# A change to a kernel

A Trainium2 kernel in raw Bass. Each change is traced through the code before it is run; then its result is given, and at the end why.

## The inputs

From the reference program:

~~~python
D_MODEL = 1024
BATCH = 1
SEQ = 512
DEPTH = 2
GRID_W = 64
CTX_LEN = 256
N_EVEN = (DEPTH + 1) // 2
N_ODD = DEPTH // 2
EPS = 1e-6
ML_HEADS = 4
ML_DK = 64
ML_DV = 128
ML_CHUNK = 64
SC_WIDTH = D_MODEL // 2
CONV_K = 3
HYB_SIZES = (ML_HEADS * ML_DK, ML_HEADS * ML_DK, ML_HEADS * ML_DV, ML_HEADS * ML_DV, 4 * ML_HEADS, SC_WIDTH, SC_WIDTH, SC_WIDTH)
HYB_IN = sum(HYB_SIZES)
HYB_OUT = ML_HEADS * ML_DV + SC_WIDTH
ATT_HEADS = 16
KV_HEADS = 4
HEAD_DIM = 64
ATT_IN = (ATT_HEADS + 2 * KV_HEADS) * HEAD_DIM
Q_BLOCK = 128
ROPE_THETA = 10000.0
MLP_HIDDEN = 4 * D_MODEL
MEM_LEN = 256
ROPE_THETA_2 = 500000.0
MLA_HEADS = 8
MLA_NOPE = 64
MLA_ROPE = 32
MLA_V = 64
MLA_Q_LORA = 384
MLA_KV_LORA = 256
DIFF_HEADS = 8
DIFF_D = 64
DIFF_ROT = DIFF_D // 4
MEM_HEADS = 4
MEM_HD = 128
N_BRANCH = 3
D_FF = 4 * D_MODEL
DEEPNORM_ALPHA = (2 * DEPTH) ** 0.25
DEEPNORM_BETA = (8 * DEPTH) ** -0.25
LN_EPS = 1e-5
MLA_OUT = MLA_HEADS * MLA_V
DIFF_QK = DIFF_HEADS * 2 * DIFF_D
def setup_inputs(seed=0):
    out = dict(first_inputs(seed))
    for name, value in second_inputs(seed + 1).items():
        if name != "x":
            out[name + "_2"] = value
    return out
def setup_inputs(seed=0):
    import zlib
    import numpy as np
    out = dict(_drawn_inputs(seed))
    spreads = {}
    factors = {'mlstm_norm_g': 5.931,
     'q_norm_g': 8.0,
     'k_norm_g': 8.0,
     'b_gate_2': 8.0,
     'mla_q_norm_2': 8.0,
     'mla_kv_norm_2': 8.0,
     'mla_w_uq_2': 3.527,
     'diff_lambda_2': 5.394,
     'diff_subln_2': 8.0}
    for name, (base, spread) in spreads.items():
        noise = np.random.default_rng([zlib.crc32(name.encode()), seed]).standard_normal(out[name].shape)
        drawn = base * np.exp(spread * noise) if base else spread * noise
        out[name] = __import__('jax').numpy.asarray(drawn.astype(out[name].dtype))
    for name, factor in factors.items():
        out[name] = (out[name] * factor).astype(out[name].dtype)
    return out
~~~

## The kernel

This version passes the check below. Parts that the changes do not touch are left out, as marked.

~~~python
from contextlib import ExitStack, contextmanager
import concourse.bass as bass
from concourse import mybir
F32, F32R, I32 = mybir.dt.float32, mybir.dt.float32r, mybir.dt.int32
ACT, ALU, AXX, AXXY = mybir.ActivationFunctionType, mybir.AluOpType, mybir.AxisListType.X, mybir.AxisListType.XY
P = 128
D, KT = 1024, 8
CTX, SEQ = 256, 512
TOK = CTX + SEQ
HALF = TOK // 2
X0 = CTX
EPS, LN_EPS = 1e-6, 1e-5
ML_HEADS, ML_DV = 4, 128
ALPHA = (2 * 2) ** 0.25
# ... lines 15 to 20 left out
X_SEGS = ((X0, SEQ),)
# ... lines 22 to 26 left out
    def next(self, n=1):
        self.k += n
        return self.base + self.k
# ... lines 30 to 37 left out
        self.output_done, self.roots_done, self.diag_ready, self.scaled = Count(), Count(), Count(), Count()
    def per_layer(self, engine):
        if engine == "pe":
            return [(self.exps_done, 48), (self.combined, 64), (self.low_ready, 16), (self.raw_done, 40),
                    (self.operands_ready, 16), (self.values_ready, 16), (self.output_done, 8), (self.diag_ready, 8)]
        if engine == "act":
            return [(self.maxima_ready, 48), (self.turned_ready, 24), (self.scaled, 8)]
        return [(self.scored, 96), (self.exps_done, 48), (self.high_done, 128), (self.raw_done, 40),
                (self.output_done, 8), (self.roots_done, 8)]
class Tiles:
    def __init__(self, done, entered, free=None):
        self.done, self.entered, self.free = done, entered, free
        self.at, self.count, self.uses = 0, Count(), [Count() for _ in range(4)]
    def take(self, pe):
        b = self.at % 4
        self.at += 1
        pe.wait_ge(self.free[b], self.uses[b].next())
        return b
    def look(self, eng):
        b = self.at % 4
        self.at += 1
        eng.wait_ge(self.done, self.count.next())
        return b
    def skip(self, n=1):
        self.at += n
        self.count.next(n)
@contextmanager
def repeat(eng, trips, tiles, n_tiles, counts=(), chain=None):
# ... lines 66 to 74 left out
    tiles.at = 0
# ... lines 76 to 87 left out
    tiles.at = 0
    for (c, s), (b, k) in zip(pairs, starts):
        c.base, c.k = b, k + trips * s
def build(nc, a, out, n_blocks, extra):
    with ExitStack() as ctx:
# ... lines 93 to 96 left out
        psum = ctx.enter_context(nc.psum_tensor("psum", [P, 8, 512], F32))
        X = sb("X", [P, KT, TOK])
        Hh, Hl = sb("Hh", [P, KT, TOK], F32R), sb("Hl", [P, KT, TOK], F32R)
# ... lines 100 to 102 left out
        M = sb("M", [P, 4096])
# ... lines 104 to 108 left out
        diag = sb("diag", [P, 4, P], F32R)
        S0, S1 = sb("S0", [P, 512]), sb("S1", [P, 512])
        tab = sb("tab", [P, 4 * SEQ])
        const = sb("const", [P, CONST_COLS])
        ident, ones, bones, rot0, rot1, rot2 = (const[:, i * P:(i + 1) * P] for i in range(6))
# ... lines 114 to 116 left out
        lvec = sb("lvec", [P, NLVEC])
        mod = sb("mod", [P, 12, KT, 2])
        sc = sb("sc", [P, 64])
# ... lines 120 to 130 left out
        tile_done = sem("tile_done")
        bank_free = [sem(f"bank_free{b}") for b in range(4)]
        acc_done, acc_free = sem("acc_done"), sem("acc_free")
        handed, hand_free = sem("handed"), sem("hand_free")
        v_chain, a_chain = sem("v_chain"), sem("a_chain")
        for_pe, for_act = sem("for_pe"), sem("for_act")
        loaded, layer_loaded, stored = sem("loaded"), sem("layer_loaded"), sem("stored")
# ... lines 138 to 141 left out
        x_final, loops_entered = sem("x_final"), sem("loops_entered")
# ... lines 143 to 146 left out
        output_done, roots_done, diag_ready, scaled = sem("output_done"), sem("roots_done"), sem("diag_ready"), sem("scaled")
        keys_scaled = sem("keys_scaled")
        spread_done = sem("spread_done")
# ... lines 150 to 154 left out
        def _(sp):
# ... lines 156 to 169 left out
            def load_weights(i, s):
                sp.wait_ge(w_low, 2 * i + s + 1)
                sp.dma_start(raw[:, s], a["wstream"][2 * i + s, :, :]).then_inc(w_landed[s], 16)
            staged = ADA_FIRST
            for n in range(2, 28):
                while staged < ADA_BLOCKS and staged - ADA_FIRST - ADA_SLOTS < 4 * (n - 2):
                    if staged >= ADA_FIRST + ADA_SLOTS:
                        sp.wait_ge(*ada_read[staged - ADA_SLOTS])
                    s = staged % ADA_SLOTS
                    sp.dma_start(stage[:, s], a["ada"][staged, :, :]).then_inc(stage_landed[s], 16)
                    staged += 1
                load_weights(n // 2, n % 2)
            assert staged == ADA_BLOCKS
# ... lines 183 to 191 stand in the diff
            with pool.Fori(0, n_blocks // 2) as i:
                for s in range(2):
                    pool.wait_ge(w_high, 2 * i + s + 1)
                    for q in range(4):
                        c = slice(q * WORDS // 4, (q + 1) * WORDS // 4)
                        last = pool.tensor_tensor(Wl[:, s, c], raw[:, s, c], Wh[:, s, c].bitcast(F32), ALU.subtract)
                    last.then_inc(w_low, 1)
        act_program(nc, block, names, n_blocks, extra)
        dve_program(nc, block, names, a, out)
VEC, LVEC = {}, {}
# ... lines 202 to 205 left out
    at = 0
# ... lines 207 to 210 left out
NVEC, NLVEC = VEC[None], LVEC[None]
# ... lines 212 to 222 left out
    return (P * j, n, P * j) if d == "f" else (0, P * (j + 1), P * j)
def latent_scratch(v):
# ... lines 225 to 238 stand in the diff
PI_BELOW = 3.1415925
ROUND = 1.5 * 2 ** 23
def act_program(nc, block, v, n_blocks, extra):
    X, M, hand, raw, Wh, psum, vec, lvec, sc, tab = (v[n] for n in ("X", "M", "hand", "raw", "Wh", "psum", "vec", "lvec", "sc", "tab"))
    S0, S1, D32 = v["S0"], v["S1"], v["D32"]
    handed, hand_free, a_chain, for_act = v["handed"], v["hand_free"], v["a_chain"], v["for_act"]
    @block.scalar
    def _(act):
        tiles = Tiles(v["tile_done"], v["loops_entered"])
        blocks, landed = [0], [Count(), Count()]
        slots, given, wants, own = [0], Count(), Count(), Count()
        p_slot, pv = [0], Count()
        def next_weights():
            s = blocks[0] % 2
            blocks[0] += 1
            act.wait_ge(v["w_landed"][s], landed[s].next(16))
            act.activation(Wh[:, s], raw[:, s], ACT.Copy).then_inc(v["w_high"], 1)
        def give(src, func, n, p=slice(0, P), pieces=None, **kw):
            s = slots[0] % 2
            slots[0] += 1
            act.wait_ge(hand_free, given.next())
            if pieces is None:
                pieces = ((slice(0, n), src, kw),)
            for cols, one, k in pieces:
                last = act.activation(hand[p, s, cols], one, func, **k)
            last.then_inc(handed, 1)
        def from_bank(b, n, func, p=slice(0, P), **kw):
            give(psum[p, b, 0:n], func, n, p, **kw)
        def loop(trips, n_tiles, n_blocks, n_hand, n_wants, n_pv=0, more=()):
            assert n_blocks % 2 == 0 and n_hand % 2 == 0
            counts = [(landed[0], 8 * n_blocks), (landed[1], 8 * n_blocks), (given, n_hand), (wants, n_wants), (pv, n_pv)]
            return repeat(act, trips, tiles, n_tiles, counts + list(more))
        def used(n=1):
            for _ in range(n):
                b = tiles.look(act)
            next_weights()
            return b
# ... lines 276 to 282 left out
        def squares(k, segs):
            for t0, n in segs:
                give(X[:, k, t0:t0 + n], ACT.Square, n)
# ... lines 286 to 297 stand in the diff
            scaled, _ = norm_scratch(v, at)
            for k in range(KT):
                act.wait_ge(for_act, wants.next())
                for lo, hi, c in SPANS[2 - len(segs):]:
# ... lines 302 to 320 stand in the diff
                for m in range(KT):
# ... lines 322 to 328 stand in the diff
            tiles.skip(4 * keys_per)
            if ahead:
                ahead()
            for kt in range(nk):
# ... lines 333 to 337 left out
                act.activation(psum[:, b, :], psum[:, b, :], ACT.Exp, scale=scale).then_inc(handed, 1)
        def sums(*copies):
            act.wait_ge(v["acc_done"], pv.base + (pv.k + 2))
            for dst, src in copies:
                last = act.activation(S0[dst, :], src, ACT.Copy)
# ... lines 343 to 407 left out
        mlp(ALL_SEGS, squared=True)
        shifted_rms(ALL_SEGS, 1, 0)
        diff_counts = DiffCounts()
        attention_act(act, v, tiles, next_weights, diff_counts)
        act.wait_ge(for_act, wants.next())
        act.dma_start(M[:, 0:512].bitcast(I32), v["a"]["pos"]).then_inc(v["layer_loaded"], 16)
        for m in range(KT):
            used()
            updated_squares(m, X_SEGS)
            if m in SINE_TILES:
                t = SINE_TILES.index(m) ^ 1
                act.wait_ge(for_act, wants.next())
                act.activation(tab[:, t * SEQ:(t + 1) * SEQ], v["stage"][:, t // 2, 0:SEQ], ACT.Sin).then_inc(v["sines"], 1)
        shifted_rms(X_SEGS, 1, 1)
        act.wait_ge(for_act, wants.next())
        act.dma_start(M[:, 0:2048].rearrange("p (k t) -> p k t", t=CTX),
                      v["a"]["memT"].rearrange("(k p) t -> p k t", p=P)).then_inc(v["layer_loaded"], 16)
# ... lines 425 to 437 stand in the diff
        for m in range(0, KT, 2 if paired else 1):
            bs = []
            for j in range(2 if paired else 1):
                b = used()
                from_bank(b, SEQ, ACT.Sigmoid, bias=lvec[:, LVEC["b_gate"] + i * KT + m + j:LVEC["b_gate"] + i * KT + m + j + 1])
            used(2 if paired else 1)
    kv, kv_sq, q_sq, _, _, _ = latent_scratch(v)
    act.wait_ge(v["layer_loaded"], 64 + 16 * l)
    def latent_queries(t):
# ... lines 447 to 449 left out
        act.activation(q_sq[t], psum[:, b, :], ACT.Square).then_inc(v["handed"], 1)
# ... lines 451 to 457 left out
    from_bank(tiles.look(act), 4, ACT.Sqrt, scale=1.0 / 256, bias=sc[:, 60:61])
# ... lines 459 to 469 left out
    with loop(2, 18, 6, 0, 0, 4):
        for _ in range(2):
            used()
            used()
            used()
# ... lines 475 to 486 stand in the diff
    k32, k2 = v["tab"][:, 0:TOK], v["tab"][:, TOK:2 * TOK]
    M = v["M"]
    q_raw, q_sq = ([M[:, (t + j) * SEQ:(t + j + 1) * SEQ] for j in range(2)] for t in (2, 4))
    v_raw = M[:, 6 * SEQ:6 * SEQ + TOK]
# ... lines 491 to 496 left out
def attention_act(act, v, tiles, next_weights, counts):
    psum, vec = v["psum"], v["vec"]
    Gh, Ph, Kh, Qh, Vh = (v[n] for n in ("Gh", "Ph", "Kh", "Qh", "Vh"))
    exp, k32, k2, q_raw, q_sq, v_raw, neg, bias, total, roots, root_q = attention_views(v)
    def exps(g, u):
        act.wait_ge(v["maxima_ready"], counts.maxima_ready.next())
        t, qt = u // 4, u % 4
# ... lines 504 to 507 left out
    def high_weights(u):
        for i in range(3):
            b = tiles.look(act)
            act.activation(key_rows(Gh, Ph, i, u % 4), psum[:, b, :].rearrange("p (k q) -> p k q", q=P),
                           ACT.Copy).then_inc(v["high_done"], 1)
# ... lines 513 to 559 left out
        more = g < 3
# ... lines 561 to 598 left out
def latent_act(act, v, tiles, from_bank, next_weights, counts):
    psum, X, stage, soft, S0 = (v[n] for n in ("psum", "X", "stage", "soft", "S0"))
    root_q = latent_scratch(v)[4]
    Hh, Gh, Kh, Qh, Vh = (v[n] for n in ("Hh", "Gh", "Kh", "Qh", "Vh"))
    def exps(n):
        s, j = n % 3, n % 2
        act.wait_ge(v["maxima_ready"], counts.maxima_ready.next())
        for c in range(2):
            last = act.activation(stage[:, s, c * SEQ:(c + 1) * SEQ], psum[:, 4 + 2 * j + c, :], ACT.Exp,
                                  scale=root_q[:, 2 * j + c:2 * j + c + 1], bias=soft[:, 4 * j + c:4 * j + c + 1], accum_out=soft[:, 4 * j + 2 + c:4 * j + 3 + c])
        last.then_inc(v["exps_done"], 1)
    def raw_queries():
        b = tiles.look(act)
        act.activation(S0[0:96, :], psum[0:96, b, :], ACT.Copy, scale=96 ** -0.5).then_inc(v["raw_done"], 1)
    def keys_and_raw_values(head):
        b = tiles.look(act)
# ... lines 615 to 620 stand in the diff
    def high_values():
        b = tiles.look(act)
        act.activation(Vh[:, 0:4, :], psum[:, b, :].rearrange("p (a d) -> p a d", d=P), ACT.Copy).then_inc(v["high_done"], 1)
    def high_weights(qt):
        b = tiles.look(act)
        act.activation(Hh[:, qt // 2:KT:2, qt % 2 * P:(qt % 2 + 1) * P], psum[:, b, :].rearrange("p (a q) -> p a q", q=P),
                       ACT.Copy).then_inc(v["high_done"], 1)
    def high_output(head):
        b = tiles.look(act)
        rows = slice(64 * (head % 2), 64 * (head % 2) + 64)
        act.activation(Gh[rows, head // 2, X0:TOK], psum[64:128, b, :], ACT.Copy).then_inc(v["high_done"], 1)
    raw_queries()
    from_bank(tiles.look(act), 4, ACT.Sqrt, scale=1.0 / 384, bias=v["sc"][:, 60:61])
# ... lines 634 to 640 stand in the diff
        exps(2 * h + 1)
        if more:
            raw_queries()
        if before:
            high_output(h - 1)
        if more:
# ... lines 647 to 658 stand in the diff
    Hh, Gh, Kh, Qh, Vh = (v[n] for n in ("Hh", "Gh", "Kh", "Qh", "Vh"))
    def halves(x):
        return x.rearrange("p (a t) -> p a t", t=CTX)
    def exps(n):
        s, j = n % 3, n % 2
        act.wait_ge(v["maxima_ready"], counts.maxima_ready.next())
        for c in range(2):
            last = act.activation(stage[:, s, c * SEQ:(c + 1) * SEQ], psum[:, 4 + 2 * j + c, :], ACT.Exp,
                                  bias=soft[:, 4 * j + c:4 * j + c + 1], accum_out=soft[:, 4 * j + 2 + c:4 * j + 3 + c])
        last.then_inc(v["exps_done"], 1)
    def take_raw(c, scale=1.0):
        b = tiles.look(act)
        act.activation(X[:, 2 * c:2 * c + 2, 0:CTX], halves(psum[:, b, :]), ACT.Copy, scale=scale).then_inc(v["raw_done"], 1)
        next_weights()
    def high_weights(qt):
        b = tiles.look(act)
        act.activation(Hh[:, qt // 2:KT:2, qt % 2 * P:(qt % 2 + 1) * P], psum[:, b, :].rearrange("p (a q) -> p a q", q=P),
                       ACT.Copy).then_inc(v["high_done"], 1)
# ... lines 677 to 699 left out
        more, before = h < 7, h > 0
# ... lines 701 to 730 left out
def pe_program(nc, block, v, n_blocks):
    Hh, Hl, Gh, Gl, Wh, Wl = (v[n] for n in ("Hh", "Hl", "Gh", "Gl", "Wh", "Wl"))
    Ph, Pl, Qh, Ql, Kh, Kl, Vh, Vl = (v[n] for n in ("Ph", "Pl", "Qh", "Ql", "Kh", "Kl", "Vh", "Vl"))
    psum, S0, S1, M, tab, diag, onesr = (v[n] for n in ("psum", "S0", "S1", "M", "tab", "diag", "onesr"))
    ones, bones, ident, rot0, rot1, rot2 = (v[n] for n in ("ones", "bones", "ident", "rot0", "rot1", "rot2"))
    @block.tensor
    def _(pe):
        tiles = Tiles(v["tile_done"], v["loops_entered"], v["bank_free"])
        n_block, low, ready, acc = [0], Count(2), Count(), Count()
        p_slot = [0]
        def weights(width=P):
# ... lines 742 to 745 left out
        def loop(trips, n_tiles, n_blocks, n_ready, n_acc=0, more=()):
            return repeat(pe, trips, tiles, n_tiles, [(low, n_blocks), (ready, n_ready), (acc, n_acc)] + list(more))
        def wait_ready(n=1):
            pe.wait_ge(v["for_pe"], ready.next(n))
# ... lines 750 to 760 left out
            mm.then_inc(v["tile_done"], 1)
        def project_tokens(w, cols, act_tile, token_tiles, ks=range(KT)):
# ... lines 763 to 768 left out
            mm.then_inc(v["tile_done"], 1)
        def project_first(ws, segs):
            banks = [[tiles.take(pe) for _ in segs] for _ in ws]
            for k in range(KT):
                wait_ready()
                for w, bs in zip(ws, banks):
                    for b, (t0, n) in zip(bs, segs):
                        mm = mm3(psum[:, b, 0:n], (w[0][:, k, :], w[1][:, k, :]),
                                 (Hh[:, k, t0:t0 + n], Hl[:, k, t0:t0 + n]), k == 0, k == KT - 1)
                        if k == KT - 1:
                            mm.then_inc(v["tile_done"], 1)
        def exact(dst_rows, n, lhsT, rhs):
# ... lines 781 to 790 stand in the diff
            tt = 0
            for S, (_, n) in zip((S0, S1), segs):
# ... lines 793 to 795 left out
            mm.then_inc(v["tile_done"], 1)
            _, diags = norm_scratch(v, at)
# ... lines 798 to 809 stand in the diff
                w = weights()
                for t0, width in segs:
                    project(w, slice(0, P), H, t0, width)
            with loop(3, 16 * n, 16, KT * n):
                back(segs)
                for m in range(KT):
# ... lines 816 to 822 stand in the diff
                for c in range(keys_per):
                    b = tiles.take(pe)
                    pe.matmul(psum[:, b, 0:width], Qh[rows, qb * P:(qb + 1) * P], Kh[rows, c * width:(c + 1) * width],
                              start=True, stop=True).then_inc(v["tile_done"], 1)
# ... lines 827 to 834 left out
                          stop=True).then_inc(v["tile_done"], 1)
# ... lines 836 to 879 left out
                    mm.then_inc(v["tile_done"], 1)
# ... lines 881 to 887 left out
            mm.then_inc(v["tile_done"], 1)
# ... lines 889 to 905 left out
            mm.then_inc(v["tile_done"], 1)
# ... lines 907 to 946 left out
                            True, True).then_inc(v["tile_done"], 1)
# ... lines 948 to 970 left out
        diff_counts = DiffCounts()
        attention_pe(pe, v, tiles, weights, project, project_first, mm3, exact, diff_counts)
        wait_ready()
        for m in range(KT):
            w = weights()
            project(w, slice(0, P), G, X0, SEQ)
        rms_stats(X_SEGS)
# ... lines 978 to 993 stand in the diff
            wait_ready()
            pe.matmul(psum[:, 5, :], ones, kv_diag, start=True, stop=True).then_inc(v["spread_done"], 1)
            project(weights(), slice(0, P), H, X0, SEQ)
            wait_ready()
            exact(P, 2, ones[0:64, :], v["sc"][0:64, 16:18])
# ... lines 999 to 1005 stand in the diff
            with loop(2, 18, 6, 2 * 4, 2):
                for _ in range(2):
                    w = weights()
# ... lines 1009 to 1014 left out
                    attend(slice(0, P), 2, 1, (4, 5))
            branch(2, (weights, project, wait_ready), H, G, True)
# ... lines 1017 to 1024 stand in the diff
    H, G, Ph, Pl = (v["Hh"], v["Hl"]), (v["Gh"], v["Gl"]), v["Ph"], v["Pl"]
    Qh, Ql, Kh, Kl, Vh, Vl = (v[n] for n in ("Qh", "Ql", "Kh", "Kl", "Vh", "Vl"))
    exp, k32, k2, q_raw, q_sq, v_raw = attention_views(v)[:6]
# ... lines 1028 to 1051 left out
            mm.then_inc(v["tile_done"], 1)
# ... lines 1053 to 1062 left out
        mm.then_inc(v["tile_done"], 1)
# ... lines 1064 to 1069 left out
    def square_sums(t):
        b = tiles.take(pe)
        pe.wait_ge(v["raw_done"], counts.raw_done.next(3 if t == 0 else 1))
        at = 0
        if t == 0:
            for tt in range(6):
                pe.matmul(psum[:, b, at:at + 1], k2[:, tt * P:(tt + 1) * P], bones[:, 0:1], start=True, stop=True)
                at += 1
        for qt in range(4):
            mm = pe.matmul(psum[:, b, at:at + 2], q_sq[t][:, qt * P:(qt + 1) * P], bones[:, 0:P:64], start=True, stop=True)
            at += 2
        mm.then_inc(v["tile_done"], 1)
# ... lines 1082 to 1097 left out
            mm.then_inc(v["tile_done"], 1)
# ... lines 1099 to 1109 left out
        more = g < 3
# ... lines 1111 to 1144 left out
    psum, X, stage, S0, ident, rot1 = (v[n] for n in ("psum", "X", "stage", "S0", "ident", "rot1"))
    Hh, Hl, Qh, Ql, Kh, Kl, Vh, Vl = (v[n] for n in ("Hh", "Hl", "Qh", "Ql", "Kh", "Kl", "Vh", "Vl"))
# ... lines 1147 to 1161 left out
        mm.then_inc(v["tile_done"], 1)
# ... lines 1163 to 1171 left out
        mm.then_inc(v["tile_done"], 1)
    def turned_values(head):
        b = tiles.take(pe)
        for tt in range(4):
            mm = pe.transpose(psum[:, b, tt * P:(tt + 1) * P], X[:, 4 + 2 * (head % 2) + tt // 2, tt % 2 * P:(tt % 2 + 1) * P], ident)
        mm.then_inc(v["tile_done"], 1)
# ... lines 1178 to 1184 left out
            mm.then_inc(v["tile_done"], 1)
# ... lines 1186 to 1192 left out
        mm.then_inc(v["tile_done"], 1)
# ... lines 1194 to 1198 left out
        more, before = h < 7, h > 0
# ... lines 1200 to 1216 left out
    psum, X, stage, S1, hand = (v[n] for n in ("psum", "X", "stage", "S1", "hand"))
    Hh, Hl, Qh, Ql, Kh, Kl, Vh, Vl = (v[n] for n in ("Hh", "Hl", "Qh", "Ql", "Kh", "Kl", "Vh", "Vl"))
    ones, ident, rot2 = v["ones"], v["ident"], v["rot2"]
# ... lines 1220 to 1233 left out
        mm.then_inc(v["tile_done"], 1)
# ... lines 1235 to 1240 left out
        for tt in range(4):
            mm = pe.transpose(psum[:, b, tt * P:(tt + 1) * P], X[:, 6 + tt // 2, tt % 2 * P:(tt % 2 + 1) * P], ident)
        mm.then_inc(v["tile_done"], 1)
# ... lines 1244 to 1250 left out
        mm.then_inc(v["tile_done"], 1)
    def square_sums():
        b = tiles.take(pe)
        pe.wait_ge(v["output_done"], counts.output_done.next())
        for qt in range(4):
            mm = pe.matmul(psum[:, b, qt:qt + 1], S1[:, qt * P:(qt + 1) * P], ones[:, 0:1], start=True, stop=True)
        mm.then_inc(v["tile_done"], 1)
# ... lines 1258 to 1269 left out
        mm.then_inc(v["tile_done"], 1)
# ... lines 1271 to 1277 left out
        more, before = h < 7, h > 0
# ... lines 1279 to 1307 left out
    weights, project, wait_ready = tools
    for m in range(0, KT, 2 if paired else 1):
        for _ in range(2 if paired else 1):
# ... lines 1311 to 1319 left out
def dve_program(nc, block, v, a, out):
    X, M, tab, hand, psum, S0, S1 = (v[n] for n in ("X", "M", "tab", "hand", "psum", "S0", "S1"))
    Hh, Hl, Gh, Gl, Kh, Kl, Qh, Ql, Vh, Vl, Ph, Pl = (v[n] for n in ("Hh", "Hl", "Gh", "Gl", "Kh", "Kl", "Qh", "Ql", "Vh", "Vl", "Ph", "Pl"))
    vec, lvec, mod, sc, ident, ones, diag, acol = (v[n] for n in ("vec", "lvec", "mod", "sc", "ident", "ones", "diag", "acol"))
    D32, selh, masks, arow = v["D32"], v["selh"], v["masks"], v["arow"]
    chain_sem = v["v_chain"]
    @block.vector
    def _(dve):
        tiles = Tiles(v["tile_done"], v["loops_entered"])
        chain, took, pv, spread = Count(), Count(), Count(), Count()
        slot, p_slot = [0], [0]
        A = sc[:, 0:16]
        def do(ins):
            ins.then_inc(chain_sem, 1)
            dve.wait_ge(chain_sem, chain.next())
        def tt(dst, x, y, op):
            do(dve.tensor_tensor(dst, x, y, op))
        def ts(dst, x, s0, op0, s1=None, op1=None):
            do(dve.tensor_scalar(dst, x, s0, s1, op0, op1) if op1 else dve.tensor_scalar(dst, x, s0, None, op0))
        def stt(dst, x, s, y, op0, op1):
            do(dve.scalar_tensor_tensor(out=dst, in0=x, scalar=s, in1=y, op0=op0, op1=op1))
        def cp(dst, x):
            do(dve.tensor_copy(dst, x))
# ... lines 1343 to 1348 left out
        def take(n, p=slice(0, P)):
            dve.wait_ge(v["handed"], took.next())
            s = slot[0] % 2
            slot[0] += 1
            return hand[p, s, 0:n]
        def give_back():
            dve.sem_inc(v["hand_free"], 1)
        def look():
            b = tiles.look(dve)
            return b
        def free(b):
            dve.sem_inc(v["bank_free"][b], 1)
        def for_pe():
            dve.sem_inc(v["for_pe"], 1)
        def for_act():
            dve.sem_inc(v["for_act"], 1)
        def loop(trips, n_tiles, n_hand, n_pv=0, links=512, more=()):
            return repeat(dve, trips, tiles, n_tiles, [(took, n_hand), (pv, n_pv)] + list(more), (chain_sem, chain, links))
# ... lines 1367 to 1369 left out
        def bank_rstd(dst, n):
            b = look()
            rstd_of(dst, n)
            free(b)
# ... lines 1374 to 1381 left out
        def rms(segs, layer, which, at=1024):
# ... lines 1383 to 1394 left out
            for lo, hi, c in parts:
                w = (hi - lo) // P
                col = sc[:, 40 + lo // P:40 + hi // P]
                dve.tensor_tensor(diags[:, lo:hi].rearrange("p (b q) -> p b q", q=P), ident.unsqueeze(1).broadcast_to([P, w, P]),
                                  col.unsqueeze(2).broadcast_to([P, w, P]), ALU.mult).then_inc(v["for_pe"], 1)
            for k in range(KT + 2):
                if k < KT:
                    for lo, hi, c in parts:
                        if k == 0:
                            dve.wait_ge(v["spread_done"], spread.next())
# ... lines 1405 to 1407 left out
                if k > 1:
                    dve.wait_ge(v["handed"], took.next())
                    for lo, hi, c in parts:
# ... lines 1411 to 1446 stand in the diff
                b = look()
                if part is None:
                    stt(X[:, m, t0:t0 + n], X[:, m, t0:t0 + n], 1.0, psum[:, b, 0:n], ALU.mult, ALU.add)
# ... lines 1450 to 1474 left out
        def mlp(segs, part):
            n = len(segs)
            hidden(segs)
            with loop(3, 16 * n, 8 * n):
                for m in range(KT):
                    add_gated(m, segs, part)
                hidden(segs)
# ... lines 1482 to 1563 left out
        def keep_ada(q):
            b = look()
            i, m = q // 4, 2 * (q % 4)
            at = VEC["ada_b"] + 8 * i + m
# ... lines 1568 to 1574 left out
                sum_ada(ADA_FIRST // 2 + point)
        for q in range(ADA_FIRST // 2):
            sum_ada(q)
# ... lines 1578 to 1585 stand in the diff
        gb = [look(), look()]
        for d in range(2):
            for j in range(2):
# ... lines 1589 to 1775 left out
        for m in range(KT):
            add_gated(m, X_SEGS, 6 + 5)
            split(Hh[:, m, X0:TOK], Hl[:, m, X0:TOK], X[:, m, X0:TOK])
            for_pe()
# ... lines 1780 to 1786 stand in the diff
            neg_lam, gain = sc[:, 18:19], sc[:, 19:20]
            def inverse_roots(dst):
# ... lines 1789 to 1792 left out
            def low_latent(t):
                b = look()
                dve.wait_ge(v["handed"], took.next())
# ... lines 1796 to 1863 left out
            with loop(2, 18, 4, 4) as i:
                for e in range(2):
# ... lines 1866 to 1877 left out
                    dve.sem_inc(v["acc_free"], 1)
                    split_to(Gh[:, 2 * i + e, X0:TOK], Gl[:, 2 * i + e, X0:TOK], S1[:])
            branch(2, True)
            for m in range(KT):
                split(Gh[:, m, X0:TOK], Gl[:, m, X0:TOK], M[:, m * SEQ:(m + 1) * SEQ])
                for_pe()
            for m in range(KT):
# ... lines 1885 to 1898 stand in the diff
    exp, k32, k2, q_raw, q_sq, v_raw, neg, bias, total, roots, root_q = attention_views(v)
    cosA, sinA = M[:, 0:SEQ], M[:, SEQ:2 * SEQ]
    diag = v["hand"][:].rearrange("p s c -> p (s c)")[:, 0:TOK].rearrange("p (b q) -> p b q", q=P)
    def maxima(g, u):
        t, qt = u // 4, u % 4
# ... lines 1904 to 1907 left out
        dve.sem_inc(v["maxima_ready"], 1)
# ... lines 1909 to 1917 left out
    def low_weights(u):
        for i in range(3):
            b = look()
            high()
            tt(key_rows(Gl, Pl, i, u % 4), psum[:, b, :].rearrange("p (k q) -> p k q", q=P),
               key_rows(Gh, Ph, i, u % 4).bitcast(F32), ALU.subtract)
            free(b)
        dve.sem_inc(v["low_ready"], 1)
# ... lines 1926 to 2029 left out
def latent_dve(dve, v, look, free, do, tt, ts, tables, root_q, query_roots, counts):
# ... lines 2031 to 2079 left out
    def low_weights(qt):
        b = look()
        high()
        at = (slice(None), slice(qt // 2, KT, 2), slice(qt % 2 * P, (qt % 2 + 1) * P))
        tt(Hl[at], psum[:, b, :].rearrange("p (a q) -> p a q", q=P), Hh[at].bitcast(F32), ALU.subtract)
        free(b)
# ... lines 2086 to 2097 left out
    dve.sem_inc(v["operands_ready"], 1)
    for h in range(8):
# ... lines 2100 to 2106 left out
        if before:
            low_output(h - 1)
        if more:
# ... lines 2110 to 2119 stand in the diff
    psum, X, stage, soft, S0, ident = (v[n] for n in ("psum", "X", "stage", "soft", "S0", "ident"))
    Hh, Hl, Gh, Gl, Kh, Kl, Qh, Ql, Vh, Vl = (v[n] for n in ("Hh", "Hl", "Gh", "Gl", "Kh", "Kl", "Qh", "Ql", "Vh", "Vl"))
    def halves(x):
# ... lines 2123 to 2125 left out
    diag = v["hand"][:, 0, :].rearrange("p (b q) -> p b q", q=P)
# ... lines 2127 to 2143 left out
    def low_weights(qt, b):
        high()
        at = (slice(None), slice(qt // 2, KT, 2), slice(qt % 2 * P, (qt % 2 + 1) * P))
        tt(Hl[at], psum[:, b, :].rearrange("p (a q) -> p a q", q=P), Hh[at].bitcast(F32), ALU.subtract)
        free(b)
        if qt == 3:
            dve.sem_inc(v["low_ready"], 1)
# ... lines 2151 to 2254 left out
    def mlp(w1, w2):
        for q in range(4):
            for m in range(KT):
                yield block(w1, q * D + m * P)
            for m in range(KT):
                yield block(w2, m * P, slice(q * D, (q + 1) * D))
# ... lines 2261 to 2396 left out
~~~

## The check

Each version is built for the chip and then run in the instruction-level simulator with its race detector on. The run must end, and the outputs must be finite and agree with the reference within bounds. A version can fail by a data race, a semaphore race, a deadlock, NaN or inf, wrong values, a read of memory that it has not written, or a refusal by the build. The simulator fills memory that was never written with NaN and refuses most reads of bytes that still belong to an earlier tile. The race detector takes semaphore waits and drains, with what follows from them, as order. Queue order serves between TensorE's matmuls and transposes, except in the row-tile case below; on another engine it does not order a compute instruction's write after an earlier compute instruction's read, whatever the distance. It also counts as data races, when nothing orders them, two engines on one PSUM bank and 32-partition quadrant, reads included; two matmuls from different row tiles of one tiling mode into one bank and quadrant; and two Pool instructions in which different Q7 cores both read or both write the same 16 partitions, the cores being counted from each operand's start partition. A wait on an engine's compute instruction covers its earlier compute instructions. Most reads of SBUF or PSUM bytes last written under another tensor's name are refused, padding included.

## Change 1, to the kernel above

~~~diff
--- before.py
+++ after.py
@@ -183,9 +183,10 @@
             with sp.Fori(14, n_blocks // 2) as i:
                 for s in range(2):
                     load_weights(i, s)
-            sp.wait_ge(x_final, 1)
-            sp.dma_start(out.rearrange("(k p) t -> p k t", p=P), X[:, :, X0:TOK]).then_inc(stored, 16)
-            sp.wait_ge(stored, 16)
+            for k in range(KT):
+                sp.wait_ge(x_final, 3 * KT + k + 1)
+                sp.dma_start(out[k * P:(k + 1) * P, :], X[:, k, X0:TOK]).then_inc(stored, 16)
+            sp.wait_ge(stored, 16 * KT)
         @block.gpsimd
         def _(pool):
             pool.sem_inc(w_low, 2)
@@ -225,14 +226,20 @@
     M = v["M"]
     kv, kv_sq, q_sq = ([M[:, t * SEQ:(t + 1) * SEQ] for t in ts] for ts in ((0, 1), (2, 3), (4, 5, 6)))
     return kv, kv_sq, q_sq, M[:, 7 * SEQ:8 * SEQ], v["sc"][:, 48:52], v["sc"][:, 52:56]
+def layer_norm_scratch(v):
+    M, sc = v["M"], v["sc"]
+    scaled = [M[:, i * SEQ:(i + 1) * SEQ] for i in range(3)]
+    diags = [M[:, i * SEQ:(i + 1) * SEQ] for i in range(3, 6)]
+    return scaled, diags, [sc[:, at:at + 4] for at in (32, 36, 40, 56)], sc[:, 0:8]
 def norm_scratch(v, at):
     M = v["M"]
     return [M[:, at + TOK * i:at + TOK * (i + 1)] for i in range(3)], M[:, at + 3 * TOK:at + 4 * TOK]
 DIFF_TILES = 6 + 8 * 13 - 2 - 6 + 2
 MLA_TILES = 3 + 8 * 9 - 1 - 3 + 1
-SECOND_READY = 14 + 1 + 1 + 2 * 8 + 1 + KT + 2 + 8 + 4 * 8 + 2
+SECOND_READY = 22 + 1 + 1 + 2 * 8 + 1 + KT + 2 + 8 + 4 * 8 + 2
 SECOND_TILES = ((1, 10 + MLA_TILES + 16 + DIFF_TILES + 16), (2, 18), (1, 26 + 8), (3, 16), (1, 8 + 2))
 SINE_TILES = (2, 3, 4, 5)
+CENTRED = ((), (), (), (), (0, 1), (2, 3, 4), (5, 6), (7,))
 MASKED = -1.0e30
 TWO_PI = 6.283185307179586
 TWO_PI_PARTS = (6.28125, 0.0019350051879882812, 3.019916050561733e-07)
@@ -286,12 +293,30 @@
         def updated_squares(k, segs):
             act.wait_ge(for_act, wants.next())
             squares(k, segs)
-        def layer_norm(segs):
-            from_bank(tiles.look(act), segs[0][1], ACT.Copy, scale=1.0 / D)
+        def used_centred(m):
+            tiles.look(act)
+            if m < KT - 1:
+                next_weights()
+            if m == 2:
+                tiles.skip(1)
+            for k in CENTRED[m]:
+                updated_squares(k, X_SEGS)
+            if m == KT - 1:
+                next_weights()
+        def shifted_layer_norm(bcol, residual):
+            scaled, _, (_, _, variance, _), residual_b = layer_norm_scratch(v)
+            tiles.skip(1)
             act.wait_ge(for_act, wants.next())
+            give(variance, ACT.Sqrt, 4, bias=sc[:, 61:62])
             for k in range(KT):
-                squares(k, segs)
-            from_bank(tiles.look(act), segs[0][1], ACT.Sqrt, scale=1.0 / D, bias=sc[:, 61:62])
+                act.wait_ge(for_act, wants.next())
+                bias = v["lvec"][:, bcol + k:bcol + k + 1]
+                act.activation(v["Hh"][:, k, X0:TOK], scaled[k % 3], ACT.Identity, bias=bias).then_inc(handed, 1)
+                if residual:
+                    last = act.activation(X[:, k, X0:TOK], scaled[k % 3], ACT.Identity, scale=ALPHA, bias=residual_b[:, k:k + 1])
+                else:
+                    last = act.activation(X[:, k, X0:TOK], scaled[k % 3], ACT.Identity, bias=bias)
+                last.then_inc(v["x_final"], 1)
         def shifted_rms(segs, layer, which, at=1024):
             shift = 0 if which == 0 else 3
             from_bank(tiles.look(act), sum(n for _, n in segs) // P, ACT.Sqrt, scale=1.0 / D, bias=sc[:, 60:61])
@@ -302,19 +327,13 @@
                     last = act.activation(v["Hh"][:, k, lo:hi], scaled[k % 3][:, lo:hi],
                                           ACT.Identity, bias=v["mod"][:, 6 * layer + shift, k, c:c + 1])
                 last.then_inc(handed, 1)
-        def shifted_layer_norm(bcol):
-            for k in range(KT):
-                act.wait_ge(for_act, wants.next())
-                T, bias = M[:, k * SEQ:(k + 1) * SEQ], v["lvec"][:, bcol + k:bcol + k + 1]
-                act.activation(v["Hh"][:, k, X0:TOK], T, ACT.Identity, bias=bias)
-                act.activation(X[:, k, X0:TOK], T, ACT.Identity, bias=bias).then_inc(handed, 1)
         def hidden(segs):
             for m in range(KT):
                 bs = [tiles.look(act) for _ in segs]
                 next_weights()
                 for b, (t0, w) in zip(bs, segs):
                     from_bank(b, w, ACT.Relu)
-        def mlp(segs, squared=False):
+        def mlp(segs, squared=False, centred=False):
             n = len(segs)
             hidden(segs)
             with loop(3, 16 * n, 16, 8 * n, 0):
@@ -322,7 +341,10 @@
                     used(n)
                 hidden(segs)
             for m in range(KT):
-                used(n)
+                if centred:
+                    used_centred(m)
+                else:
+                    used(n)
                 if squared:
                     updated_squares(m, segs)
         def attend(nk, keys_per, scale, ahead=None):
@@ -425,13 +447,13 @@
         mlp(X_SEGS)
         act.wait_ge(v["layer_loaded"], 48)
         act.sem_inc(v["exps_done"], 2)
-        with loop(2, SECOND_TILES, 162, 192 - 104 - 8, 2 + 2 * KT, 8, diff_counts.per_layer("act")) as l:
+        with loop(2, SECOND_TILES, 162, 192 - 104 - 10, 18 + 2 * KT, 8, diff_counts.per_layer("act")) as l:
             act.wait_ge(v["layer_used"], 1 + l)
             act.dma_start(lvec[:], v["a"]["lvec"][l, :, :]).then_inc(v["layer_loaded"], 16)
-            second_act(act, v, tiles, used, give, from_bank, loop, l, layer_norm, mlp, attend, sums, shifted_layer_norm, wants,
+            second_act(act, v, tiles, used, used_centred, give, from_bank, loop, l, mlp, attend, sums, shifted_layer_norm, wants,
                        next_weights, diff_counts)
         last_weights()
-def second_act(act, v, tiles, used, give, from_bank, loop, l, layer_norm, mlp, attend, sums, shifted_layer_norm, wants,
+def second_act(act, v, tiles, used, used_centred, give, from_bank, loop, l, mlp, attend, sums, shifted_layer_norm, wants,
                next_weights, diff_counts):
     lvec, sc, psum = v["lvec"], v["sc"], v["psum"]
     def branch(i, paired):
@@ -475,12 +497,10 @@
             attend(2, 1, 128 ** -0.5)
     branch(2, True)
     for m in range(KT):
-        used()
-    layer_norm(X_SEGS)
-    shifted_layer_norm(LVEC["ln1_b"])
-    mlp(X_SEGS)
-    layer_norm(X_SEGS)
-    shifted_layer_norm(LVEC["ln2_b"])
+        used_centred(m)
+    shifted_layer_norm(LVEC["ln1_b"], True)
+    mlp(X_SEGS, centred=True)
+    shifted_layer_norm(LVEC["ln2_b"], False)
 def attention_views(v):
     flat = v["stage"].rearrange("p s c -> p (s c)")
     exps = [flat[:, 1536 * s:1536 * (s + 1)] for s in range(2)]
@@ -615,6 +635,7 @@
         r = 4 + 2 * (head % 2)
         act.activation(Kh[0:64, 0:SEQ], psum[0:64, b, :], ACT.Copy).then_inc(v["high_done"], 1)
         act.activation(X[:, r:r + 2, 0:CTX], psum[:, b, :].rearrange("p (a t) -> p a t", t=CTX), ACT.Copy).then_inc(v["raw_done"], 1)
+        next_weights()
     def high_queries():
         act.wait_ge(v["turned_ready"], counts.turned_ready.next())
         act.activation(Qh[0:96, :], S0[0:96, :], ACT.Copy).then_inc(v["high_done"], 1)
@@ -634,7 +655,6 @@
     tiles.skip(1)
     high_queries()
     keys_and_raw_values(0)
-    next_weights()
     for h in range(8):
         more, before = h < 7, h > 0
         exps(2 * h)
@@ -647,12 +667,12 @@
             tiles.skip(1)
             keys_and_raw_values(h + 1)
         high_values()
+        high_weights(0)
+        high_weights(1)
         if more:
             high_queries()
-        for qt in range(4):
-            high_weights(qt)
-        if more:
-            next_weights()
+        high_weights(2)
+        high_weights(3)
     high_output(7)
 def diff_act(act, v, tiles, next_weights, counts):
     psum, X, stage, soft, S0, S1 = (v[n] for n in ("psum", "X", "stage", "soft", "S0", "S1"))
@@ -781,10 +801,28 @@
             b = tiles.take(pe)
             pe.matmul(psum[0:dst_rows, b, 0:n], lhsT, rhs, start=True, stop=True).then_inc(v["tile_done"], 1)
         H, G = (Hh, Hl), (Gh, Gl)
+        def column_sums(b, at, x):
+            for qt in range(4):
+                mm = pe.matmul(psum[:, b, at + qt:at + qt + 1], x[:, qt * P:(qt + 1) * P], ones[:, 0:1], start=True, stop=True)
+            return mm
+        def spread(bank, diag):
+            wait_ready()
+            pe.matmul(psum[:, bank, :], ones, diag, start=True, stop=True).then_inc(v["spread_done"], 1)
+        def centre(m):
+            if m == 2:
+                wait_ready()
+                column_sums(tiles.take(pe), 0, S0).then_inc(v["tile_done"], 1)
+            if m == 3:
+                spread(5, layer_norm_scratch(v)[1][0])
         def layer_stats():
-            for _ in range(2):
-                wait_ready()
-                exact(P, SEQ, ones, S0[:])
+            b = tiles.take(pe)
+            wait_ready()
+            column_sums(b, 0, S0)
+            wait_ready()
+            column_sums(b, 4, S1).then_inc(v["tile_done"], 1)
+            _, (_, shift_diag, root_diag), _, _ = layer_norm_scratch(v)
+            spread(6, shift_diag)
+            spread(4, root_diag)
         def rms_stats(segs, at=1024):
             wait_ready()
             b = tiles.take(pe)
@@ -798,12 +836,14 @@
             for lo, hi, c in SPANS[2 - len(segs):]:
                 wait_ready()
                 pe.matmul(psum[:, 5 - c, 0:hi - lo], ones, diags[:, lo:hi], start=True, stop=True).then_inc(v["spread_done"], 1)
-        def back(segs):
+        def back(segs, beside=None):
             for m in range(KT):
                 w = weights()
                 for j, (t0, width) in enumerate(segs):
                     project(w, slice(0, P), G, t0, width, per_k=len(segs) if m == 0 and j == 0 else 0)
-        def mlp(segs):
+                if beside:
+                    beside(m)
+        def mlp(segs, beside=None):
             n = len(segs)
             project_first([weights()], segs)
             for m in range(1, KT):
@@ -816,7 +856,7 @@
                     w = weights()
                     for t0, width in segs:
                         project(w, slice(0, P), H, t0, width)
-            back(segs)
+            back(segs, beside)
         def attend(rows, nk, keys_per, accs, wait_acc=True, ahead=None):
             width = nk * P // keys_per
             for qb in range(4):
@@ -978,16 +1018,13 @@
         mlp(X_SEGS)
         with loop(2, SECOND_TILES, 162, SECOND_READY, 4, diff_counts.per_layer("pe")):
             _, kv_sq, q_sq, kv_diag, _, _ = latent_scratch(v)
-            def column_sums(squares):
+            def square_sums(squares):
                 wait_ready()
-                b = tiles.take(pe)
-                for qt in range(4):
-                    mm = pe.matmul(psum[:, b, qt:qt + 1], squares[:, qt * P:(qt + 1) * P], ones[:, 0:1], start=True, stop=True)
-                mm.then_inc(v["tile_done"], 1)
+                column_sums(tiles.take(pe), 0, squares).then_inc(v["tile_done"], 1)
             project_first([weights()], X_SEGS)
             for m in range(1, 3):
                 project(weights(), slice(0, P), H, X0, SEQ)
-            column_sums(kv_sq[0])
+            square_sums(kv_sq[0])
             project(weights(), slice(0, P), H, X0, SEQ)
             wait_ready()
             exact(96, SEQ, rot1[0:96, 0:96], S0[0:96, :])
@@ -999,7 +1036,7 @@
             project(weights(), slice(0, P), H, X0, SEQ)
             wait_ready()
             cq = [tuple(g[:, 4 + t, X0:TOK] for g in G) for t in range(3)]
-            latent_pe(pe, v, tiles, weights, mm3, exact, cq, n_block, lambda: column_sums(q_sq[0]), diff_counts)
+            latent_pe(pe, v, tiles, weights, mm3, exact, cq, n_block, lambda: square_sums(q_sq[0]), diff_counts)
             branch(0, (weights, project, wait_ready), H, G, True)
             diff_pe(pe, v, tiles, weights, project, mm3, exact, diff_counts)
             branch(1, (weights, project, wait_ready), H, G, False)
@@ -1017,8 +1054,9 @@
             for m in range(KT):
                 w = weights()
                 project(w, slice(0, P), G, X0, SEQ, per_k=1 if m == 0 else 0)
+                centre(m)
             layer_stats()
-            mlp(X_SEGS)
+            mlp(X_SEGS, centre)
             layer_stats()
 def attention_pe(pe, v, tiles, weights, project, project_first, mm3, exact, counts):
     psum, hand, ident, ones, bones, rot0 = (v[n] for n in ("psum", "hand", "ident", "ones", "bones", "rot0"))
@@ -1411,36 +1449,69 @@
                         stt(Hl[:, k - 2, lo:hi], T[(k - 2) % 3][:, lo:hi], mod[:, 6 * layer + shift, k - 2, c:c + 1],
                             Hh[:, k - 2, lo:hi].bitcast(F32), ALU.add, ALU.subtract)
                     for_pe()
-        def layer_norm(gcol, bcol):
+        def centred_sums(m):
             x = lambda k: X[:, k, X0:TOK]
-            tt(S0[:], x(0), x(1), ALU.add)
-            for k in range(2, KT):
-                tt(S0[:], S0[:], x(k), ALU.add)
-            for_pe()
+            _, (centre_diag, _, _), (centre, _, _, _), _ = layer_norm_scratch(v)
+            if m == 1:
+                tt(S0[:], x(0), x(1), ALU.add)
+                for_pe()
+            if m == 2:
+                b = look()
+                ts(centre, psum[:, b, 0:4], 1.0 / (2 * P), ALU.mult)
+                free(b)
+                spread_columns(centre_diag, centre)
+            if m > 1:
+                tt(S0[:], S0[:], x(m), ALU.add)
+            if m == KT - 1:
+                for_pe()
+            if m == 4:
+                dve.wait_ge(v["spread_done"], spread.next())
+            for k in CENTRED[m]:
+                tt(x(k), x(k), psum[:, 5, :], ALU.subtract)
+                for_act()
+                if k > 0:
+                    add_centred_square(k - 1)
+            if m == KT - 1:
+                add_centred_square(KT - 1)
+                for_pe()
+        def add_centred_square(k):
+            sq = take(SEQ)
+            if k == 0:
+                cp(S1[:], sq)
+            else:
+                tt(S1[:], S1[:], sq, ALU.add)
+            give_back()
+        def spread_columns(diag, col):
+            dve.tensor_tensor(diag.rearrange("p (b q) -> p b q", q=P), ident.unsqueeze(1).broadcast_to([P, 4, P]),
+                              col.unsqueeze(2).broadcast_to([P, 4, P]), ALU.mult).then_inc(v["for_pe"], 1)
+        def layer_norm(gcol, bcol, residual):
+            x = lambda k: X[:, k, X0:TOK]
+            T, (_, shift_diag, root_diag), (centre, shift, variance, root), residual_b = layer_norm_scratch(v)
+            if residual:
+                ts(residual_b, lvec[:, bcol:bcol + KT], ALPHA, ALU.mult)
             b = look()
-            mu = take(SEQ)
-            for k in range(KT):
-                tt(x(k), x(k), mu, ALU.subtract)
-            give_back()
+            stt(shift, psum[:, b, 0:4], 1.0 / D, centre, ALU.mult, ALU.subtract)
+            tt(root, shift, shift, ALU.mult)
+            stt(variance, psum[:, b, 4:8], 1.0 / D, root, ALU.mult, ALU.subtract)
+            ts(variance, variance, 0.0, ALU.max)
             free(b)
             for_act()
-            for k in range(KT):
-                sq = take(SEQ)
-                if k == 0:
-                    cp(S0[:], sq)
-                else:
-                    tt(S0[:], S0[:], sq, ALU.add)
-                give_back()
-            for_pe()
-            bank_rstd(S0[:], SEQ)
-            T = lambda k: M[:, k * SEQ:(k + 1) * SEQ]
-            for k in range(KT + 1):
+            spread_columns(shift_diag, shift)
+            do(dve.reciprocal(root, take(4)))
+            give_back()
+            spread_columns(root_diag, root)
+            dve.wait_ge(v["spread_done"], spread.next())
+            for k in range(KT + 2):
                 if k < KT:
-                    stt(T(k), x(k), lvec[:, gcol + k:gcol + k + 1], S0[:], ALU.mult, ALU.mult)
+                    tt(x(k), x(k), psum[:, 6, :], ALU.subtract)
+                    if k == 0:
+                        dve.wait_ge(v["spread_done"], spread.next())
+                    stt(T[k % 3], x(k), lvec[:, gcol + k:gcol + k + 1], psum[:, 4, :], ALU.mult, ALU.mult)
                     for_act()
-                if k > 0:
+                if k > 1:
                     dve.wait_ge(v["handed"], took.next())
-                    tt(Hl[:, k - 1, X0:TOK], x(k - 1), Hh[:, k - 1, X0:TOK].bitcast(F32), ALU.subtract)
+                    stt(Hl[:, k - 2, X0:TOK], T[(k - 2) % 3], lvec[:, bcol + k - 2:bcol + k - 1],
+                        Hh[:, k - 2, X0:TOK].bitcast(F32), ALU.add, ALU.subtract)
                     for_pe()
         def add_gated(m, segs, part):
             for t0, n in segs:
@@ -1578,8 +1649,6 @@
             if q > 0:
                 keep_ada(q - 1)
         keep_ada(ADA_FIRST // 2 - 1)
-        def finish():
-            dve.sem_inc(v["x_final"], 1)
         dve.wait_ge(v["masks_loaded"], 16)
         rms(ALL_SEGS, 0, 0, 0)
         t0, f = tab[0:4, 0:TOK], tab[0:4, TOK:2 * TOK]
@@ -1780,7 +1849,7 @@
             split(Gh[:, m, 0:CTX], Gl[:, m, 0:CTX], M[:, m * CTX:(m + 1) * CTX])
         dve.sem_inc(v["layer_used"], 1)
         diff_counts.exps_done.next(2)
-        with loop(2, SECOND_TILES, 192 + 2 * KT - 72 - 32 + 5, 4 * 2, links=8192, more=diff_counts.per_layer("dve") + [(spread, 1)]) as l:
+        with loop(2, SECOND_TILES, 192 + 2 * KT - 72 - 32 + 3, 4 * 2, links=8192, more=diff_counts.per_layer("dve") + [(spread, 7)]) as l:
             dve.wait_ge(v["layer_loaded"], 64 + 16 * l)
             kv, kv_sq, q_sq, kv_diag, root_q, root_kv = latent_scratch(v)
             cosM, sinM, cosD, sinD = (tab[:, t * SEQ:(t + 1) * SEQ] for t in range(4))
@@ -1885,14 +1954,14 @@
                 b = look()
                 stt(X[:, m, X0:TOK], X[:, m, X0:TOK], ALPHA, psum[:, b, :], ALU.mult, ALU.add)
                 free(b)
-            layer_norm(LVEC["ln1_g"], LVEC["ln1_b"])
-            ts(X[:, :, X0:TOK], X[:, :, X0:TOK], ALPHA, ALU.mult)
+                centred_sums(m)
+            layer_norm(LVEC["ln1_g"], LVEC["ln1_b"], True)
             mlp(X_SEGS, None)
             for m in range(KT):
                 add_gated(m, X_SEGS, None)
-            layer_norm(LVEC["ln2_g"], LVEC["ln2_b"])
+                centred_sums(m)
+            layer_norm(LVEC["ln2_g"], LVEC["ln2_b"], False)
             dve.sem_inc(v["layer_used"], 1)
-        finish()
 def attention_dve(dve, v, look, free, do, tt, ts, stt, counts):
     psum, vec, S0, ident, M = (v[n] for n in ("psum", "vec", "S0", "ident", "M"))
     Gh, Gl, Ph, Pl, Kh, Kl, Qh, Ql, Vh, Vl = (v[n] for n in ("Gh", "Gl", "Ph", "Pl", "Kh", "Kl", "Qh", "Ql", "Vh", "Vl"))
@@ -2110,10 +2179,12 @@
             rotate()
             low_keys()
         low_values()
+        low_weights(0)
+        low_weights(1)
         if more:
             low_queries()
-        for qt in range(4):
-            low_weights(qt)
+        low_weights(2)
+        low_weights(3)
         dve.sem_inc(v["low_ready"], 1)
     low_output(7)
 def diff_dve(dve, v, look, free, do, tt, ts, stt, tables, neg_lam, gain, counts):
~~~

### Trace

1. Hunks in order.
 - sp output: eight DMAs, each waiting on `x_final` at 25..32; `stored` waits for 128.
 - Scratch: `layer_norm_scratch` puts three scaled tiles at M[0:1536], three diags at M[1536:3072], and columns in `sc` at 32, 36, 40, 56 and 0:8. `SECOND_READY` goes from 14 to 22, and `CENTRED` is added.
 - ACT: `used_centred` and a new `shifted_layer_norm` with three rotating tiles, `handed` on the Hh write and `x_final` on the X write. Loop counts change.
 - `latent_act` / `latent_dve`: weights fetched inside `keys_and_raw_values`, query halves moved between weights 1 and 2.
 - PE: `column_sums`, `spread`, `centre`, `layer_stats` (banks 5, 6, 4), `back(..., beside)`.
 - DVE: `centred_sums`, `add_centred_square`, `spread_columns`, new `layer_norm`; `finish` removed; spread count 1 to 7.

2. Output counts. `x_final` rises 8 per `shifted_layer_norm`, with two calls per layer and two layers, giving 32. The last call moves it from 24 to 32, and sp waits for `3 * KT + k + 1`, 25 at k=0 and 32 at k=7. All increments come from ACT. No printed code writes X[:, k, X0:TOK] after that. The eight output row ranges are disjoint, and `16 * KT` is awaited only once all are issued. The DMAs are sound.

3. Count of `for_pe` per layer norm. DVE gives 1 at m=1, 1 from `spread_columns` at m=2, 2 at m=7 (S0, then S1), and 2 for shift and root: 6. PE waits in `centre(2)`, in `spread(5)`, twice in `layer_stats`, and in two spreads: 6. Formerly it was 2, so two norms add 8, matching 14 to 22. Spreads: 3 per norm times 2 plus the latent one is 7, as declared.

4. Hand and `wants` counts. ACT gives 8 squares and one Sqrt per norm, 9 against the old 10, so 2 less per layer, and `- 8` becomes `- 10`. DVE takes 8 + 1 + 8 = 17 against 18, so `+ 5` becomes `+ 3`. ACT wants 8 + 1 + 8 = 17 per norm, 34 in all, and `18 + 2 * KT` is 34. The hand count stays even.

5. Tiles. Each norm takes one tile in `centre(2)` and one in `layer_stats`. ACT skips one at m=2 and one in `shifted_layer_norm`; DVE looks at both. The order is tile 2, then the sums tile, then tile 3 on PE, and DVE calls `look()` for the sums within `centred_sums(2)`. These agree with the old total of two.

6. Could the centring cycle? PE at m=2 needs `for_pe` from DVE m=1; PE at m=3 needs the diag from DVE m=2; DVE at m=4 waits for `spread_done`, issued after project 3. ACT at m=4 fetches weights before waiting on `for_act`. DVE signals x(0) and x(1), then takes square 0; ACT has two slots. At m=7 ACT delays `next_weights` past the square of 7, which needs only DVE work already reachable from tile 7. No cycle appears.

7. S0 and the banks. PE reads S0 = x0+x1; DVE rewrites it at m=2 only after `look()` on the sums tile, so that write is ordered. Bank 5 is written after DVE's ready signal and read by DVE after `spread_done`. Banks 6 and 4 are read at k=0 after one and two spread waits. Tile rotation uses banks 0..3, so no bank is shared there. `add_centred_square` uses S1, which PE reads only after the later `for_pe`. `spread_columns` skips `do`, but what follows does not touch its diag or its column before PE has answered.

8. The latent reorder: ACT's sequence is values, weights 0, weights 1, queries, weights 2, weights 3, and DVE's is the same. Weight fetches stay at 8 (heads 0..7, one in each `keys_and_raw_values`). Part of the matching PE lines is left out.

9. Rotating tiles in the final scaling. The DVE loop writes `stt(T[k % 3], ...)`, does `for_act()`, then for k > 1 waits for one more `handed` and forms Hl for k-2. ACT per k waits on `for_act`, runs the Hh activation with `.then_inc(handed, 1)`, and then runs a second activation reading the same `scaled[k % 3]` into X, whose increment is `last.then_inc(v["x_final"], 1)`. Question: what protects the second read when DVE reuses a tile?
 - DVE k=0 writes T[0]; k=1 writes T[1]; k=2 writes T[2], then waits for handed of Hh 0 and reads T[0] for Hl 0.
 - DVE k=3 subtracts bank 6 and writes T[0] again. Its waits so far cover Hh 0 only. ACT's X activation for k=0 comes after Hh 0 in ACT's queue, and a wait on Hh 0 covers earlier instructions, not that later one.
 - The wait that would cover it, handed of Hh 1, is met by DVE only after the T[0] write, in the tail of k=3.

10. Other edges that might close it. DVE never waits on `x_final`; only sp does. `spread_done` comes from PE at k=0 and says nothing about ACT's X write. `for_act` runs from DVE to ACT. The `do` chain is DVE's own. The Sqrt hand precedes these activations. So ACT's read of M[:, 0:512] for X 0 and DVE's write at k=3 are unordered. The same holds at k=4 (T[1] against X 1's read), and at k=7 (T[1] against X 4's read). The old code put `handed` on the X activation and gave each k its own T, so neither half of this existed there. `shifted_rms` also rotates three tiles, but its only reads of the tile come no later than the instruction that carries `handed`.

11. Does X itself race later? With residual, `add_gated` at m=0 in the MLP comes after DVE has taken Relu hands that ACT issued after all eight X writes, so those are covered. DVE's x(k) read before ACT's X write is covered by `do` and `for_act`. Only the tile reuse stays open.

12. Weighing. Counts, tiles, banks and the output DMAs balance, so no hang is expected, and operands look legal (one PSUM tensor input per DVE instruction). The write-after-read on the scaled tile is missing its edge on every schedule, first at k=3 of the first layer norm in the second network's loop. Timing may well leave the values right, but the race detector goes by waits. The forecast is a data race on M between ACT's X activation and DVE's `stt` into T[0].

Verdict before the run: it fails with a data race (chance of passing: 5 in 100).

### Result

The version failed with a data race.

~~~text
RaceCondition: Single-core race (core 0)
WRITE(M) without proper synchronization with prior op READ(M) which is Activation instruction #1245, but this WRITE is only synchronized with Activation instructions through #1244.
Prior Instruction I-18214 : ACT Activation out=[dt.float32@X_set+256:[[6144, 128], [1, 512]]] in=[dt.float32@M_set:[[4096, 128], [1, 512]], dt.float32@sc_set:[[64, 128], [1, 1]], 1.4142135623730951, 0] func=ActivationFunctionType.Identity  update:S[x_final]++1
Current Instruction I-28742 : DVE TensorScalarPtr wait:S[v_chain]>=R[DVE_tmp_28739] out=[dt.float32@M_set:[[4096, 128], [1, 512]]] in=[dt.float32@X_set+2560:[[6144, 128], [1, 512]], dt.float32@lvec_set+33:[[68, 128], [1, 1]], dt.float32@psum_set+2048:[[4096, 128], [1, 512]]] op0=AluOpType.mult reverse0=False op1=AluOpType.mult reverse1=False apply_transpose=False is_tensor_scalar_addr=False is_scalar_tensor_tensor=True is_tensor_tensor_scan=False negate_second_output=False  update:S[v_chain]++1
~~~

## Trying a fix

Step 9 found this: Activation #1245, `x_final` write of X 0, reads `scaled[0]`; DVE's `stt` into `T[0]` at k=3 is synchronized only through #1244, Hh 0. Putting the X activation before the one carrying `handed` lets the existing wait cover both reads, leaving counts alone.

~~~diff
--- before.py
+++ after.py
@@ -312,5 +312,4 @@
                 act.wait_ge(for_act, wants.next())
                 bias = v["lvec"][:, bcol + k:bcol + k + 1]
-                act.activation(v["Hh"][:, k, X0:TOK], scaled[k % 3], ACT.Identity, bias=bias).then_inc(handed, 1)
                 if residual:
                     last = act.activation(X[:, k, X0:TOK], scaled[k % 3], ACT.Identity, scale=ALPHA, bias=residual_b[:, k:k + 1])
@@ -318,4 +317,5 @@
                     last = act.activation(X[:, k, X0:TOK], scaled[k % 3], ACT.Identity, bias=bias)
                 last.then_inc(v["x_final"], 1)
+                act.activation(v["Hh"][:, k, X0:TOK], scaled[k % 3], ACT.Identity, bias=bias).then_inc(handed, 1)
         def shifted_rms(segs, layer, which, at=1024):
             shift = 0 if which == 0 else 3
~~~

DVE waits for `handed` of Hh 0 at k=2, before rewriting `T[0]` at k=3; that wait now covers the earlier X read, and likewise for each later tile. The last `handed` also covers X 7 and its `lvec` read before `layer_used`. No semaphore count changes, and `x_final` still marks X writes. The remaining risk is a second race hidden by this one, in the centring or the reordered latent heads, whose PE side is partly left out. Chance of passing: 85 in 100.

The patched version passed the check.

The pass confirms the cause for the simulator; the patched version was not run on a chip. The patch cures the fault with the existing wait: `handed` now follows both reads of a scaled tile. The three-tile rotation stays. It gives up letting DVE form Hl for a tile, and signal PE, while ACT still writes that tile's X. No other printed line needs the same mending.

## Why change 1 failed

The check's statement decides the case: a wait on an engine's compute instruction covers its earlier compute instructions, and the message shows that it reaches no later one. Before the change, `handed` stood on the second reader, and each k had its own `T`. The Trainium skill's architecture overview calls unsynchronised access by parallel engines to the same memory a real hazard. A chip could therefore put a later tile's values into X if ACT lagged.

The trace in hindsight. The forecast before the first run was right, and steps 9 and 10 decided it: step 9 separated the activation carrying `handed` from the later reader, and step 10 ruled out the other semaphores as an edge. Step 11 is false where it says "Only the tile reuse stays open." The last X activation of a layer follows Hh 7 and reads `lvec`, while `layer_used` follows DVE's wait for Hh 7 only. So the printed lines give the next pass's `act.dma_start(lvec[:], ...)` no edge after that read; part of `repeat` is left out, and with it whatever it may wait for between passes. The old code had `handed` on that activation. The message does not report this second gap; the patched version closes it, because the last `handed` now comes after that read. Step 8 rested partly on left-out PE lines and said so. The failing run stopped at the race and did not settle steps 6 and 8; the patched version's pass supports their balance in the simulator.

To carry over. When scratch that had a slot per item becomes a rotation, find the last reader of each slot on each engine and check that the waits before reuse, direct or through another engine, reach every one of them, not just an earlier reader on the same engine.
